# A change to a kernel

A Trainium2 kernel in Tile. Each change is traced through the code before it is run; then its result is given, and at the end why.

## The inputs

From the reference program:

~~~python
D_MODEL = 1024
BATCH = 1
SEQ = 512
DEPTH = 2
MEM_LEN = 256
HEAD_DIM = 64
N_CONV_GROUPS = 6
CONV_CH = N_CONV_GROUPS * HEAD_DIM
CONV_WIDTH = 31
N_Q_HEADS = 6
N_KV_HEADS = 2
SWA_Q = N_Q_HEADS * HEAD_DIM
SWA_KV = N_KV_HEADS * HEAD_DIM
WINDOW = 128
BLOCK = 128
N_MEM_HEADS = 4
MEM_W = N_MEM_HEADS * HEAD_DIM
D_MIX = CONV_CH + SWA_Q + MEM_W
D_IN = 2 * CONV_CH + SWA_Q + 2 * SWA_KV + MEM_W
D_FF = 2816
ROPE_THETA = 10000.0
EPS = 1e-6
kernel_name = "hymba_style_conformer_swa_memory_macaron"
_drawn_inputs = setup_inputs
def setup_inputs(seed: int = 0) -> dict:
    key = jax.random.key(seed)
    ks = iter(jax.random.split(key, 32))
    f32 = jnp.float32
    def w(shape, fan_in):
        return jax.random.normal(next(ks), shape, f32) * (fan_in ** -0.5)
    def gain(shape):
        return 1.0 + 0.02 * jax.random.normal(next(ks), shape, f32)
    def bias(shape):
        return 0.02 * jax.random.normal(next(ks), shape, f32)
    L = DEPTH
    x = jax.random.normal(next(ks), (BATCH, SEQ, D_MODEL), f32)
    mem = jax.random.normal(next(ks), (BATCH, MEM_LEN, D_MODEL), f32)
    positions = jnp.broadcast_to(jnp.arange(SEQ, dtype=jnp.int32)[None, :], (BATCH, SEQ))
    return {
        "x": x,
        "mem": mem,
        "positions": positions,
        "ffn1_norm": gain((L, D_MODEL)),
        "ffn1_w1": w((L, D_MODEL, D_FF), D_MODEL),
        "ffn1_w3": w((L, D_MODEL, D_FF), D_MODEL),
        "ffn1_w2": w((L, D_FF, D_MODEL), D_FF),
        "mix_norm": gain((L, D_MODEL)),
        "w_in": w((L, D_MODEL, D_IN), D_MODEL),
        "conv_w": w((L, CONV_WIDTH, CONV_CH), CONV_WIDTH),
        "conv_b": bias((L, CONV_CH)),
        "conv_ln_g": gain((L, CONV_CH)),
        "conv_ln_b": bias((L, CONV_CH)),
        "swa_q_norm": gain((L, HEAD_DIM)),
        "swa_k_norm": gain((L, HEAD_DIM)),
        "swa_sinks": jax.random.normal(next(ks), (L, N_Q_HEADS), f32),
        "mem_norm": gain((L, D_MODEL)),
        "w_mem_kv": w((L, D_MODEL, 2 * MEM_W), D_MODEL),
        "mem_q_norm": gain((L, HEAD_DIM)),
        "mem_k_norm": gain((L, HEAD_DIM)),
        "w_out": w((L, D_MIX, D_MODEL), D_MIX),
        "ffn2_norm": gain((L, D_MODEL)),
        "ffn2_w1": w((L, D_MODEL, D_FF), D_MODEL),
        "ffn2_w3": w((L, D_MODEL, D_FF), D_MODEL),
        "ffn2_w2": w((L, D_FF, D_MODEL), D_FF),
        "final_norm": gain((L, D_MODEL)),
    }
def setup_inputs(seed=0):
    import zlib
    import numpy as np
    out = dict(_drawn_inputs(seed))
    spreads = {}
    factors = {'ffn1_norm': 4.298,
     'mix_norm': 4.484,
     'conv_ln_g': 4.572,
     'conv_ln_b': 5.1,
     'swa_q_norm': 8.0,
     'swa_k_norm': 8.0,
     'swa_sinks': 27.8,
     'mem_norm': 8.0,
     'mem_q_norm': 8.0,
     'mem_k_norm': 8.0,
     'ffn2_norm': 5.182,
     'conv_b': 2.765}
    for name, (base, spread) in spreads.items():
        noise = np.random.default_rng([zlib.crc32(name.encode()), seed]).standard_normal(out[name].shape)
        drawn = base * np.exp(spread * noise) if base else spread * noise
        out[name] = __import__('jax').numpy.asarray(drawn.astype(out[name].dtype))
    for name, factor in factors.items():
        out[name] = (out[name] * factor).astype(out[name].dtype)
    return out
~~~

## The kernel

This version passes the check below. Lines that stand in the diff are not repeated here, as marked.

~~~python
import math
from contextlib import ExitStack
import numpy as np
import concourse.bass as bass
import concourse.tile as tile
from concourse import mybir
from concourse._compat import with_exitstack
F32 = mybir.dt.float32
F32R = mybir.dt.float32r
I32 = mybir.dt.int32
AF = mybir.ActivationFunctionType
ALU = mybir.AluOpType
AX = mybir.AxisListType
ALL = slice(None)
P = 128
D = 1024
S = 512
L = 2
MEM = 256
KD = D // P
NT = S // P
FF = 2816
NF = FF // P
QUARTERS = ((0, 6), (6, 6), (12, 5), (17, 5))
CC = 3
TAPS = 31
PAD = TAPS - 1
CCH = 384
NH = 6
NM = 4
HD = 64
EPS = 1e-6
NEG = -1e30
HEADS = (0, 3, 1, 4, 2, 5)
N_FFN1, N_MIX, N_FFN2, N_FIN, N_MEM = range(5)
UNIT = 1024
NC_SMALL = CC * TAPS + 3 * CC
# ... lines 38 to 43 stand in the diff
def parts(v):
    a = cut(v, 12)
    b = cut(v - a, 12)
    return a, b, float(np.float32(v - a - b))
@with_exitstack
def trunk(ctx: ExitStack, tc: tile.TileContext, xT, memT, pos, w1a, w3a, w2a, w1b, w3b, w2b,
          wconv, wqk, wvm, wmem, wout, gains, small, rows, consts, out):
    nc = tc.nc
    V, G, A, T = nc.vector, nc.gpsimd, nc.scalar, nc.tensor
    const = ctx.enter_context(tc.tile_pool(name="const", bufs=1))
# ... lines 54 to 60 stand in the diff
    def mm():
# ... lines 62 to 71 stand in the diff
    gn = const.tile([P, L, 5, KD], F32, name="gn")
    G.dma_start(gn, gains)
    cst = const.tile([P, P + 256 + 32], F32, name="cst")
    G.dma_start(cst, consts)
    ident = cst[:, 0:P]
    mask = cst[:, P : P + 256]
    invf = cst[:, P + 256 : P + 288]
    par = const.tile([P, L, NC_SMALL], F32, name="par")
    G.dma_start(par, small)
    rw = const.tile([P, L, ROW], F32, name="rw")
    G.dma_start(rw, rows)
    posi = const.tile([P, NT], I32, name="posi")
    G.dma_start(posi, pos)
    onesq = const.tile([P, P], F32, name="onesq")
    V.memset(onesq, 1.0)
    nhalf = const.tile([P, 8], F32, name="nhalf")
    V.memset(nhalf, -0.5)
    ypad = const.tile([P, CC, PAD + S], F32, name="ypad")
    G.memset(ypad[:, :, 0:PAD], 0.0)
    onec = onesq[:, 0:1]
    nsink = const.tile([P, L, NH], F32, name="nsink")
    V.tensor_scalar(out=nsink, in0=rw[:, :, 4 * HD : 4 * HD + NH], scalar1=-1.0, scalar2=None, op0=ALU.mult)
    def split(hi, lo, x, on):
        A.activation(hi, x, AF.Copy)
        on.tensor_tensor(out=lo, in0=x, in1=hi.bitcast(F32), op=ALU.subtract)
    def split_scaled(hi, lo, x, col):
        A.activation(hi, x, AF.Copy, scale=col)
        V.scalar_tensor_tensor(out=lo, in0=x, scalar=col, in1=hi.bitcast(F32), op0=ALU.mult, op1=ALU.subtract)
    def raw_tile(src, cols):
        raw = wst.tile([P, UNIT], F32, tag="raw", name="raw", bufs=3)
        nc.sync.dma_start(raw[:, 0:cols], src)
        return raw
    def pair():
        return (wst.tile([P, UNIT], F32R, tag="whi", name="whi"), wst.tile([P, UNIT], F32R, tag="wlo", name="wlo"))
    def weights(src, cols, on):
        raw = raw_tile(src, cols)
        hi, lo = pair()
        split(hi[:, 0:cols], lo[:, 0:cols], raw[:, 0:cols], on)
        return hi, lo
    def mm3(ps, a, b, first, last):
        T.matmul(ps, a[0], b[0], start=first, stop=False)
        T.matmul(ps, a[0], b[1], start=False, stop=False)
        T.matmul(ps, a[1], b[0], start=False, stop=last)
    def at(p, *idx):
        return tuple(x[idx] for x in p)
    def blk(k, n=P):
        return slice(k * n, (k + 1) * n)
    def project(ps, w, x):
        for k in range(KD):
            mm3(ps, at(w, ALL, blk(k)), at(x, ALL, k, ALL), k == 0, k == KD - 1)
    def rsq(v, n):
        r = sm(n, f"rsq{n}")
# ... lines 124 to 130 stand in the diff
    def rms_cols(acc, n, width):
        ss = col_sums(acc, n)
        v = sm(n, f"ms{n}")
# ... lines 134 to 140 stand in the diff
        T.matmul(pr, onesq, dg.rearrange("p t q -> p (t q)"), start=True, stop=True)
        R = res.tile([P, S], F32, tag=tag, name=tag)
        A.activation(R, pr, AF.Copy)
# ... lines 144 to 158 stand in the diff
        return (res.tile([P, KD, S], F32R, tag="xhi", name="xhi"), res.tile([P, KD, S], F32R, tag="xlo", name="xlo"))
    class Next:
        def __init__(self, gain, *stats):
            self.x, self.gain, self.stats = operand(), gain, stats
        def __call__(self, d):
            split_scaled(self.x[0][:, d, :], self.x[1][:, d, :], h[:, d, :], self.gain[:, d : d + 1])
            for s, scale in self.stats:
                s.add(h[:, d, :], 1.0 if scale is None else scale[:, d : d + 1])
    def ffn(l, w1, w3, w2, x, R, last, aside=None):
        def up(f):
            pp = []
            for w in (w1, w3):
# ... lines 171 to 181 stand in the diff
        g = {}
        for n, (f0, nf) in enumerate(QUARTERS):
            ahead = 1 if n + 1 < len(QUARTERS) else 0
            for f in range(f0, f0 + nf + ahead):
                if f not in g:
                    g[f] = up(f)
            for d in range(KD):
                w = weights(w2[l, d, :, f0 * P : (f0 + nf) * P], nf * P, V)
                ps = mm()
                for j in range(nf):
                    mm3(ps, at(w, ALL, blk(j)), g[f0 + j], j == 0, j == nf - 1)
                V.scalar_tensor_tensor(out=h[:, d, :], in0=ps, scalar=0.5, in1=h[:, d, :], op0=ALU.mult, op1=ALU.add)
                if not ahead:
# ... lines 195 to 202 stand in the diff
        a, a1, a0, k, r, q, z, ang = (x[:, blk(i)].rearrange("p (t e) -> p t e", t=NT) for x in (w1, w2) for i in range(4))
        def rnd(dst, src, mul):
            V.tensor_scalar(out=dst, in0=src, scalar1=mul, scalar2=MAGIC, op0=ALU.mult, op1=ALU.add)
            V.tensor_scalar(out=dst, in0=dst, scalar1=-MAGIC, scalar2=None, op0=ALU.add)
        def mad(dst, x, c, y):
            V.scalar_tensor_tensor(out=dst, in0=x, scalar=c, in1=y, op0=ALU.mult, op1=ALU.add)
        pf = sm(NT, "pf")
        V.tensor_copy(pf, posi)
        V.tensor_tensor(out=ang, in0=invf.unsqueeze(1).to_broadcast(n), in1=pf.unsqueeze(2).to_broadcast(n), op=ALU.mult)
        C = parts(PI2)
        rnd(a, ang, 1.0 / 4096)
        mad(r, a, -4096.0, ang)
        rnd(a1, a, 1.0 / 1024)
        mad(a0, a1, -1024.0, a)
        rnd(k, r, 1.0 / PI2)
        for c in C:
            mad(r, k, -c, r)
        for x, unit in ((a0, 4096.0), (a1, 4096.0 * 1024.0)):
            Q = parts(math.fmod(unit, PI2))
            rnd(k, x, math.fmod(unit, PI2) / PI2)
            V.tensor_scalar(out=q, in0=x, scalar1=Q[0], scalar2=None, op0=ALU.mult)
            mad(q, k, -C[0], q)
            for i in (1, 2):
                V.tensor_scalar(out=z, in0=x, scalar1=Q[i], scalar2=None, op0=ALU.mult)
                mad(z, k, -C[i], z)
                V.tensor_tensor(out=q, in0=q, in1=z, op=ALU.add)
            V.tensor_tensor(out=r, in0=r, in1=q, op=ALU.add)
        def fold(dst, shift):
            V.tensor_scalar(out=dst, in0=r, scalar1=shift, scalar2=None, op0=ALU.add)
            rnd(k, dst, 1.0 / PI2)
            for c in C:
                mad(dst, k, -c, dst)
# ... lines 235 to 244 stand in the diff
    vn = res.tile([P, NT, P], F32, name="vn")
    mz = res.tile([P, 2, 2, MEM], F32, name="mz")
    for i in range(2):
        G.memset(kz[blk(1 - i, HD), i, :], 0.0)
        G.memset(mz[blk(1 - i, HD), :, i, :], 0.0)
    mvn = res.tile([P, 2, 256], F32, name="mvn")
    cv = res.tile([P, CC, S], F32, name="cv")
# ... lines 252 to 270 stand in the diff
            T.transpose(pt[:, c, :], src[:, blk(c)], ident)
# ... lines 272 to 282 stand in the diff
            pp = []
            for i in range(2):
# ... lines 285 to 328 stand in the diff
                             accum_out=den[:, n : n + 1])
            pt = bank([P, 2, 2, P], "pt")
# ... lines 331 to 344 stand in the diff
                T.transpose(pt[:, c, :], z[:, blk(c)], ident)
            for c in range(c1 - c0):
                hi, lo = at(y[CC + c0 + c], ALL, blk(b))
                split(hi, lo, pt[:, c, :], V)
# ... lines 349 to 355 stand in the diff
                T.matmul(ps[:, :, 0:W], qT[:, c, blk(b)], kz[:, :, b0 * P : b0 * P + W], start=True, stop=True)
                for i in range(2):
                    n = 2 * c + i
                    V.tensor_tensor_reduce(out=ps[:, i, 0:W], in0=ps[:, i, 0:W], in1=mask[:, 256 - W : 256], scale=1.0,
                                           scalar=nsink[:, l, n : n + 1], op0=ALU.add, op1=ALU.min, accum_out=nm[:, n : n + 1])
                weighted(c, nk, ps, nm, den, lambda j, i: vn[:, b0 + j, blk(i, HD)], po)
            V.tensor_tensor(out=es, in0=sink, in1=nm, op=ALU.add)
            A.activation(es, es, AF.Exp)
            V.tensor_tensor(out=den, in0=den, in1=es, op=ALU.add)
# ... lines 365 to 371 stand in the diff
                T.matmul(ps, qmT[:, c, blk(b)], mz[:, c], start=True, stop=True)
                V.tensor_reduce(out=nm[:, 2 * c : 2 * c + 2], in_=ps, axis=AX.X, op=ALU.min)
# ... lines 374 to 436 stand in the diff
            ps = (mm, mm, *(lambda t=t: bank([P, S], t) for t in ("sc", "sc", "pt", "pt", "po", "po")))[d]()
            for n in range(5):
                mm3(ps, at(w, ALL, blk(n)), y[CC + n], n == 0, False)
            oo.append(ps)
        for d in range(KD):
            w = weights(wout[l, d, :, 0:CCH], CCH, G)
            for n in range(CC):
                mm3(oo[d], at(w, ALL, blk(n)), y[n], False, n == CC - 1)
            V.tensor_tensor(out=h[:, d, :], in0=oo[d], in1=h[:, d, :], op=ALU.add)
            last(d)
    st = Stat("st")
    nxt = Next(gn[:, 0, N_FFN1], (st, None))
    for d in range(KD):
        nxt(d)
    R = spread(rms_cols(st.acc, NT, D), "R")
    for l in range(L):
        x, st = nxt.x, Stat("st")
        nxt = None
        def into(gain, *stats):
            def last(d):
                nonlocal nxt
                if d == 0:
# ... lines 459 to 474 stand in the diff
        else:
            def last(d):
                st.add(h[:, d, :])
        ffn(l, w1b, w3b, w2b, nxt.x, R, last)
        rf = rms_cols(st.acc, NT, D)
        if st2:
            ss = col_sums(st2.acc, NT)
            v, r2 = sm(NT, "v2"), sm(NT, "r2")
            V.tensor_tensor(out=v, in0=rf, in1=rf, op=ALU.mult)
            V.tensor_tensor(out=v, in0=ss, in1=v, op=ALU.mult)
            V.tensor_scalar(out=v, in0=v, scalar1=1.0 / D, scalar2=EPS, op0=ALU.mult, op1=ALU.add)
            V.tensor_tensor(out=r2, in0=rsq(v, NT), in1=rf, op=ALU.mult)
            R = spread(r2, "R")
        RF = spread(rf, "RL")
        for d in range(KD):
            V.scalar_tensor_tensor(out=h[:, d, :], in0=h[:, d, :], scalar=gn[:, l, N_FIN, d : d + 1], in1=RF,
                                   op0=ALU.mult, op1=ALU.mult)
            if l + 1 == L:
                nc.sync.dma_start(out[:, d, :], h[:, d, :])
def _laid_out(i):
    f = lambda n: np.asarray(i[n])
    cols = lambda a: a.reshape(a.shape[:-1] + (-1, P))
    a = {}
    a["xT"] = f("x").reshape(S, KD, P).transpose(2, 1, 0)
    a["memT"] = f("mem").reshape(MEM, KD, P).transpose(2, 1, 0)
    a["pos"] = f("positions").reshape(NT, P).T
    for s, n in (("a", "ffn1"), ("b", "ffn2")):
        for w in ("1", "3"):
            a["w" + w + s] = f(n + "_w" + w).reshape(L, KD, P, NF, P).transpose(0, 3, 2, 1, 4).reshape(L, NF, P, D)
        a["w2" + s] = f(n + "_w2").reshape(L, NF, P, KD, P).transpose(0, 3, 2, 1, 4).reshape(L, KD, P, FF)
    w = f("w_in")
    o = np.cumsum([0, CCH, CCH, CCH, P, P, 256])
    ua, ug, q, k, v, qm = (w[:, :, o[n] : o[n + 1]] for n in range(6))
    a["wconv"] = np.stack([ua, ug]).reshape(2, L, KD, P, CC, P).transpose(1, 4, 0, 3, 2, 5).reshape(L, CC, 2, P, D)
    q = q.reshape(L, D, NH, HD)[:, :, list(HEADS)].reshape(L, D, CCH)
    def rows2(m):
        n = m.shape[-1]
        return m.reshape(L, 4, 2, P, n).transpose(0, 1, 3, 2, 4).reshape(L, 4, P, 2 * n)
    a["wqk"] = rows2(np.concatenate([q, k], -1))
    a["wvm"] = rows2(np.concatenate([qm, v], -1))
    a["wmem"] = rows2(f("w_mem_kv"))
    wo = f("w_out")
    sw = wo[:, CCH : 2 * CCH].reshape(L, NH, HD, D)[:, list(HEADS)].reshape(L, CCH, D)
    wo = np.concatenate([wo[:, :CCH], sw, wo[:, 2 * CCH :]], 1)
    a["wout"] = wo.reshape(L, KD, P, KD, P).transpose(0, 3, 2, 1, 4).reshape(L, KD, P, D)
    g = np.stack([f(n) for n in ("ffn1_norm", "mix_norm", "ffn2_norm", "final_norm", "mem_norm")], 1)
    a["gains"] = g.reshape(L, 5, KD, P).transpose(3, 0, 1, 2)
    c3 = lambda n: f(n).reshape(L, CC, P).transpose(2, 0, 1)
    cw = f("conv_w").reshape(L, TAPS, CC, P).transpose(3, 0, 2, 1).reshape(P, L, CC * TAPS)
    a["small"] = np.concatenate([cw, c3("conv_b"), c3("conv_ln_g"), c3("conv_ln_b")], -1)
    r = np.concatenate([f("swa_q_norm"), f("swa_k_norm"), f("mem_q_norm"), f("mem_k_norm"), f("swa_sinks")[:, list(HEADS)]], -1)
    a["rows"] = np.broadcast_to(r, (P, L, ROW))
    qi, kj = np.arange(P)[:, None] + P, np.arange(2 * P)[None]
    band = (qi - kj >= 0) & (qi - kj < P)
    invf = (10000.0 ** (-np.arange(0, HD, 2) / HD)).astype(np.float32)
    a["consts"] = np.concatenate([np.eye(P), np.where(band, 0.0, -NEG), np.broadcast_to(invf, (P, 32))], 1).astype(np.float32)
    return {n: np.ascontiguousarray(v) for n, v in a.items()}
def kernel(**inputs):
    import concourse.bacc as bacc
    from concourse.bass_utils import run_bass_kernel_spmd
    nc = bacc.Bacc("TRN2", target_bir_lowering=False, num_devices=1)
    laid = _laid_out(inputs)
    args = {n: nc.dram_tensor(f"in_{n}", a.shape, mybir.dt.from_np(a.dtype), kind="ExternalInput").ap() for n, a in laid.items()}
    out = nc.dram_tensor("out_0", (P, KD, S), F32, kind="ExternalOutput").ap()
    with tile.TileContext(nc, schedule_with_timeline_sim=True) as tc:
        trunk(tc, out=out, **args)
    r = run_bass_kernel_spmd(nc, [{f"in_{n}": a for n, a in laid.items()}], core_ids=[0])
    got = r.results[0]["out_0"]
    return np.ascontiguousarray(got.transpose(2, 1, 0)).reshape(1, S, D)
~~~

## The check

Each version is built for the chip and then run in the instruction-level simulator with its race detector on. The run must end, and the outputs must be finite and agree with the reference within bounds. A version can fail by a data race, a semaphore race, a deadlock, NaN or inf, wrong values, a read of memory that it has not written, or a refusal by the build. The simulator fills memory that was never written with NaN and refuses most reads of bytes that still belong to an earlier tile. Tile gives a tile its slot at its first write; tiles of one tag take their slots in the order in which the code first writes them, while other ready work may be reordered; a deadlock over slots is found when the kernel is built.

## Change 1, to the kernel above

~~~diff
--- before.py
+++ after.py
@@ -38,6 +38,8 @@
 ROW = 4 * HD + NH
 PI2 = 2.0 * math.pi
 MAGIC = 12582912.0
+POOL_TAPS = 0
+ORDER = "c0 q v w0 r0 w1 r1 w2 r2 w3 r3 c1 c2 t0 t1 t2 s"
 def cut(v, bits):
     m, e = math.frexp(v)
     return math.ldexp(math.floor(m * 2**bits), e - bits)
@@ -54,7 +56,7 @@
     res = ctx.enter_context(tc.tile_pool(name="res", bufs=1))
     wst = ctx.enter_context(tc.tile_pool(name="wst", bufs=4))
     gp = ctx.enter_context(tc.tile_pool(name="gp", bufs=8))
-    tmp = ctx.enter_context(tc.tile_pool(name="tmp", bufs=8))
+    tmp = ctx.enter_context(tc.tile_pool(name="tmp", bufs=4))
     sml = ctx.enter_context(tc.tile_pool(name="sml", bufs=4))
     ps_mm = ctx.enter_context(tc.tile_pool(name="ps_mm", bufs=2, space=bass.MemoryType.PSUM))
     ps_ax = ctx.enter_context(tc.tile_pool(name="ps_ax", bufs=2, space=bass.MemoryType.PSUM))
@@ -62,10 +64,10 @@
         return ps_mm.tile([P, S], F32, tag="mm", name="mm")
     def bank(shape, tag):
         return ps_ax.tile(shape, F32, tag=tag, name=tag)
-    def tm(name):
-        return tmp.tile([P, S], F32, tag="t", name=name)
-    def sm(n, tag):
-        return sml.tile([P, n], F32, tag=tag, name=tag)
+    def tm(name, tag="t", bufs=None):
+        return tmp.tile([P, S], F32, tag=tag, name=name, **({"bufs": bufs} if bufs else {}))
+    def sm(n, name, tag="s", bufs=12):
+        return sml.tile([P, 8], F32, tag=tag, name=name, bufs=bufs)[:, 0:n]
     h = res.tile([P, KD, S], F32, name="h")
     for k in range(0, KD, 2):
         A.dma_start(h[:, k : k + 2, :], xT[:, k : k + 2, :])
@@ -124,7 +126,7 @@
         G.tensor_tensor(out=r, in0=v, in1=nhalf[:, 0:n], op=ALU.pow)
         return r
     def col_sums(acc, n):
-        ss = bank([P, 4], "po")
+        ss = bank([P, 4], "pt")
         for t in range(n):
             T.matmul(ss[:, t : t + 1], acc[:, blk(t)], onec, start=True, stop=True)
         return ss
@@ -134,7 +136,7 @@
         V.tensor_scalar(out=v, in0=ss[:, 0:n], scalar1=1.0 / width, scalar2=EPS, op0=ALU.mult, op1=ALU.add)
         return rsq(v, n)
     def spread(r, tag):
-        dg = tm("dg").rearrange("p (t q) -> p t q", t=NT)
+        dg = tm("dg", "sq", 2).rearrange("p (t q) -> p t q", t=NT)
         V.tensor_tensor(out=dg, in0=ident.unsqueeze(1).to_broadcast([P, NT, P]),
                         in1=r.unsqueeze(2).to_broadcast([P, NT, P]), op=ALU.mult)
         pr = bank([P, S], "sc")
@@ -144,15 +146,13 @@
         return R
     class Stat:
         def __init__(self, tag, n=S):
-            self.acc = res.tile([P, S], F32, tag=tag, name=tag)[:, 0:n]
-            self.first = True
-            self.n = n
+            self.acc, self.tag, self.n = None, tag, n
         def add(self, src, scale=1.0):
-            if self.first:
+            if self.acc is None:
+                self.acc = res.tile([P, S], F32, tag=self.tag, name=self.tag)[:, 0 : self.n]
                 A.activation(self.acc, src, AF.Square, scale=scale)
-                self.first = False
                 return
-            sq = tm("sq")[:, 0 : self.n]
+            sq = tm("sq", "sq", 2)[:, 0 : self.n]
             A.activation(sq, src, AF.Square, scale=scale)
             V.tensor_tensor(out=self.acc, in0=self.acc, in1=sq, op=ALU.add)
     def operand():
@@ -171,11 +171,11 @@
                 ps = mm()
                 project(ps, weights(w[l, f], 1024, V), x)
                 pp.append(ps)
-            u, s, w, g = (tm(n) for n in ("u", "s", "w", "g"))
+            u, g = tm("u", "pr", 3), tm("g")
             V.tensor_tensor(out=u, in0=pp[0], in1=R, op=ALU.mult)
-            A.activation(s, u, AF.Silu)
-            V.tensor_tensor(out=w, in0=pp[1], in1=R, op=ALU.mult)
-            V.tensor_tensor(out=g, in0=s, in1=w, op=ALU.mult)
+            A.activation(u, u, AF.Silu)
+            V.tensor_tensor(out=g, in0=pp[1], in1=R, op=ALU.mult)
+            V.tensor_tensor(out=g, in0=g, in1=u, op=ALU.mult)
             hi, lo = gp.tile([P, S], F32R, tag="ghi", name="ghi"), gp.tile([P, S], F32R, tag="glo", name="glo")
             split(hi, lo, g, V)
             return hi, lo
@@ -195,8 +195,8 @@
                     last(d)
             if aside and not n:
                 aside()
-    cs = const.tile([P, NT, 2, 32], F32, name="cs")
-    sn = const.tile([P, NT, 2, 32], F32, name="sn")
+    cs = const.tile([P, NT, 32], F32, name="cs")
+    sn = const.tile([P, NT, 32], F32, name="sn")
     def rope_tables():
         n = [P, NT, 32]
         w1, w2 = tm("rope1"), tm("rope2")
@@ -235,10 +235,8 @@
             V.tensor_scalar(out=dst, in0=dst, scalar1=3.1415925, scalar2=-3.1415925, op0=ALU.min, op1=ALU.max)
         fold(q, 0.0)
         fold(z, math.pi / 2)
-        A.activation(sn[:, :, 1, :], q, AF.Sin)
-        A.activation(cs[:, :, 0, :], z, AF.Sin)
-        A.activation(cs[:, :, 1, :], z, AF.Sin)
-        V.tensor_scalar(out=sn[:, :, 0, :], in0=sn[:, :, 1, :], scalar1=-1.0, scalar2=None, op0=ALU.mult)
+        A.activation(sn, q, AF.Sin)
+        A.activation(cs, z, AF.Sin)
     qT = res.tile([P, CC, S], F32, name="qT")
     kz = res.tile([P, 2, S], F32, name="kz")
     qmT = res.tile([P, 2, S], F32, name="qmT")
@@ -252,19 +250,29 @@
     rmem = const.tile([P, 2], F32, name="rmem")
     def heads(x):
         return x.rearrange("p (h e) -> p h e", e=HD)
-    def over_heads(row, n):
-        return row.unsqueeze(1).to_broadcast([P, n, HD])
-    def head_norm(src, n, gains_):
-        sq = tm("hsq")[:, 0 : n * HD]
-        A.activation(sq, src, AF.Square)
+    def head_scale(ps, col, n):
+        sq = tm("hsq", "sq", 2)[:, 0 : n * HD]
+        A.activation(sq, ps, AF.Square, scale=col)
         ss, v = sm(n, f"hs{n}"), sm(n, f"hv{n}")
         V.tensor_reduce(out=ss, in_=heads(sq), axis=AX.X, op=ALU.add)
         V.tensor_scalar(out=v, in0=ss, scalar1=1.0 / HD, scalar2=EPS, op0=ALU.mult, op1=ALU.add)
-        r = rsq(v, n)
-        V.tensor_tensor(out=heads(src), in0=heads(src), in1=r.unsqueeze(2).to_broadcast([P, n, HD]), op=ALU.mult)
-        for a, m, row in gains_:
-            x = heads(src[:, a * HD : (a + m) * HD])
-            V.tensor_tensor(out=x, in0=x, in1=over_heads(row, m), op=ALU.mult)
+        return rsq(v, n)
+    def per_head(x, r, n):
+        V.tensor_tensor(out=heads(x), in0=heads(x), in1=r.unsqueeze(2).to_broadcast([P, n, HD]), op=ALU.mult)
+    def row(l, i):
+        return rw[:, l, i * HD : (i + 1) * HD]
+    cg = res.tile([P, NT, 2, 2, 32], F32, name="cg")
+    sg = res.tile([P, NT, 2, 2, 32], F32, name="sg")
+    gmem = const.tile([P, HD], F32, name="gmem")
+    def tables(l):
+        n = [P, NT, 2, 32]
+        for i in range(2):
+            g = row(l, i).rearrange("p (s e) -> p s e", s=2)
+            V.tensor_tensor(out=cg[:, :, i], in0=cs.unsqueeze(2).to_broadcast(n), in1=g.unsqueeze(1).to_broadcast(n), op=ALU.mult)
+            for half, sign in ((0, -1.0), (1, 1.0)):
+                V.scalar_tensor_tensor(out=sg[:, :, i, half], in0=sn, scalar=sign,
+                                       in1=g[:, 1 - half : 2 - half, :].to_broadcast([P, NT, 32]), op0=ALU.mult, op1=ALU.mult)
+        V.tensor_tensor(out=gmem, in0=row(l, 2), in1=row(l, 3), op=ALU.mult)
     def to_columns(dst, src, n):
         pt = bank([P, n, P], "pt")
         for c in range(n):
@@ -272,11 +280,46 @@
         if dst is not None:
             A.activation(dst, pt[:, 0 : dst.shape[1], :], AF.Copy)
         return pt
+    def memory(l):
+        st = Stat("st", MEM) if l == 0 else None
+        pp = [bank([P, S], "po") for _ in range(2)]
+        for i in range(2):
+            raw = raw_tile(memT[:, 4 * i : 4 * i + 4, :], 1024)
+            m = pair()
+            for k in range(4):
+                c = blk(k, MEM)
+                split_scaled(m[0][:, c], m[1][:, c], raw[:, c], gn[:, l, N_MEM, 4 * i + k : 4 * i + k + 1])
+                if st:
+                    st.add(raw[:, c])
+            for n in range(2):
+                w = weights(wmem[l, 2 * i + n], 1024, V)
+                for t in range(2):
+                    for j in range(2):
+                        k = 2 * n + j
+                        mm3(pp[t], at(m, ALL, slice(k * MEM + t * P, k * MEM + t * P + P)), at(w, ALL, blk(j, 512)),
+                            not i and not k, i == 1 and k == 3)
+        if st:
+            V.tensor_copy(rmem, rms_cols(st.acc, 2, D))
+        for t in range(2):
+            A.activation(mvn[:, t, :], pp[t][:, 256:512], AF.Copy, scale=rmem[:, t : t + 1])
+            q = tm("mk")[:, 0:256]
+            A.activation(q, pp[t][:, 0:256], AF.Copy, scale=rmem[:, t : t + 1])
+            r = head_scale(pp[t][:, 0:256], rmem[:, t : t + 1], NM)
+            per_head(q, r, NM)
+            V.tensor_tensor(out=heads(q), in0=heads(q), in1=gmem.unsqueeze(1).to_broadcast([P, NM, HD]), op=ALU.mult)
+            pt = to_columns(None, q, 2)
+            for i in range(2):
+                e = blk(i, HD)
+                A.activation(mz[e, :, i, blk(t)], pt[e], AF.Copy, scale=-(HD**-0.5))
+    def prepare(l):
+        if l == 0:
+            rope_tables()
+        tables(l)
+        memory(l)
     def mixer(l, x, R, rc, last):
         o = CC * TAPS
         conv_w = par[:, l, 0:o].rearrange("p (c j) -> p c j", c=CC)
         conv_b, ln_g, ln_b = (par[:, l, o + i * CC : o + (i + 1) * CC] for i in range(3))
-        gq, gk, gmq, gmk = (rw[:, l, i * HD : (i + 1) * HD] for i in range(4))
         sink = rw[:, l, 4 * HD : 4 * HD + NH]
         y = [(gp.tile([P, S], F32R, tag="ghi", name="yhi"), gp.tile([P, S], F32R, tag="glo", name="ylo")) for _ in range(KD)]
         def conv_in(c):
@@ -285,44 +328,49 @@
                 ps = mm()
                 project(ps, weights(wconv[l, c, i], 1024, G), x)
                 pp.append(ps)
-            u, w, s = (tm(n) for n in ("cu", "cw", "cs"))
+            u, s = ypad[:, c, PAD:], tm("gate", "cv", 2)
             V.tensor_tensor(out=u, in0=pp[0], in1=R, op=ALU.mult)
-            V.tensor_tensor(out=w, in0=pp[1], in1=R, op=ALU.mult)
-            A.activation(s, w, AF.Sigmoid)
-            V.tensor_tensor(out=ypad[:, c, PAD:], in0=u, in1=s, op=ALU.mult)
-        conv_in(0)
-        ww = [weights(wqk[l, i], 1024, G) for i in range(4)]
-        for t in range(NT):
-            ps = mm()
-            for k in range(KD):
-                mm3(ps, at(x, ALL, k, blk(t)), at(ww[k // 2], ALL, blk(k % 2, 512)), k == 0, k == KD - 1)
-            q = tm("q")
-            A.activation(q, ps, AF.Copy, scale=rc[:, t : t + 1])
-            head_norm(q, 8, ((0, NH, gq), (NH, 2, gk)))
-            q2, q3 = tm("q2"), tm("q3")
-            qv, q2v = (z.rearrange("p (h s e) -> p h s e", s=2, e=32) for z in (q, q2))
-            for i in range(2):
-                G.tensor_tensor(out=q2v[:, :, i, :], in0=qv[:, :, 1 - i, :],
-                                in1=sn[:, t, i, :].unsqueeze(1).to_broadcast([P, 8, 32]), op=ALU.mult)
-            V.tensor_tensor(out=heads(q3), in0=heads(q), in1=over_heads(cs[:, t].rearrange("p s e -> p (s e)"), 8), op=ALU.mult)
-            V.tensor_tensor(out=q3, in0=q3, in1=q2, op=ALU.add)
-            pt = to_columns(qT[:, :, blk(t)], q3, 4)
-            for i in range(2):
-                e = blk(i, HD)
-                A.activation(kz[e, i, blk(t)], pt[e, CC, :], AF.Copy, scale=-(HD**-0.5))
-        ww = [weights(wvm[l, i], 768, G) for i in range(4)]
-        for t in range(NT):
-            ps = mm()
-            for k in range(KD):
-                mm3(ps[:, 0:CCH], at(x, ALL, k, blk(t)), at(ww[k // 2], ALL, blk(k % 2, CCH)), k == 0, k == KD - 1)
-            A.activation(vn[:, t, :], ps[:, 256:CCH], AF.Copy, scale=rc[:, t : t + 1])
-            q = tm("mq")[:, 0:256]
-            A.activation(q, ps[:, 0:256], AF.Copy, scale=rc[:, t : t + 1])
-            head_norm(q, NM, ((0, NM, gmq),))
-            to_columns(qmT[:, :, blk(t)], q, 2)
-        yn = [tmp.tile([P, 640], F32, tag="yn", name="yn", bufs=4) for _ in range(NT)]
+            V.tensor_tensor(out=s, in0=pp[1], in1=R, op=ALU.mult)
+            A.activation(s, s, AF.Sigmoid)
+            V.tensor_tensor(out=u, in0=u, in1=s, op=ALU.mult)
+        def queries():
+            ww = [weights(wqk[l, i], 1024, G) for i in range(4)]
+            for t in range(NT):
+                ps = mm()
+                for k in range(KD):
+                    mm3(ps, at(x, ALL, k, blk(t)), at(ww[k // 2], ALL, blk(k % 2, 512)), k == 0, k == KD - 1)
+                q = tm("q")
+                A.activation(q, ps, AF.Copy, scale=rc[:, t : t + 1])
+                r = head_scale(ps, rc[:, t : t + 1], 8)
+                q2 = tm("q2")
+                qv, q2v = (z.rearrange("p (h s e) -> p h s e", s=2, e=32) for z in (q, q2))
+                for i, (h0, n) in enumerate(((0, NH), (NH, 2))):
+                    for half in range(2):
+                        G.tensor_tensor(out=q2v[:, h0 : h0 + n, half, :], in0=qv[:, h0 : h0 + n, 1 - half, :],
+                                        in1=sg[:, t, i, half].unsqueeze(1).to_broadcast([P, n, 32]), op=ALU.mult)
+                for i, (h0, n) in enumerate(((0, NH), (NH, 2))):
+                    z = heads(q)[:, h0 : h0 + n, :]
+                    V.tensor_tensor(out=z, in0=z, in1=cg[:, t, i].rearrange("p s e -> p (s e)").unsqueeze(1).to_broadcast([P, n, HD]),
+                                    op=ALU.mult)
+                V.tensor_tensor(out=q, in0=q, in1=q2, op=ALU.add)
+                per_head(q, r, 8)
+                pt = to_columns(qT[:, :, blk(t)], q, 4)
+                for i in range(2):
+                    e = blk(i, HD)
+                    A.activation(kz[e, i, blk(t)], pt[e, CC, :], AF.Copy, scale=-(HD**-0.5))
+        def values():
+            ww = [weights(wvm[l, i], 768, G) for i in range(4)]
+            for t in range(NT):
+                ps = mm()
+                for k in range(KD):
+                    mm3(ps[:, 0:CCH], at(x, ALL, k, blk(t)), at(ww[k // 2], ALL, blk(k % 2, CCH)), k == 0, k == KD - 1)
+                A.activation(vn[:, t, :], ps[:, 256:CCH], AF.Copy, scale=rc[:, t : t + 1])
+                q = tm("mq")[:, 0:256]
+                A.activation(q, ps[:, 0:256], AF.Copy, scale=rc[:, t : t + 1])
+                per_head(q, head_scale(ps[:, 0:256], rc[:, t : t + 1], NM), NM)
+                to_columns(qmT[:, :, blk(t)], q, 2)
         def weighted(c, nk, scores, nm, den, values, po):
-            pr = tm("pr").rearrange("p (i k) -> p i k", i=2)
+            pr = tm("pr", "pr", 3).rearrange("p (i k) -> p i k", i=2)
             for i in range(2):
                 n = 2 * c + i
                 A.activation(pr[:, i, 0 : nk * P], scores[:, i, 0 : nk * P], AF.Exp, bias=nm[:, n : n + 1], scale=-1.0,
@@ -331,14 +379,14 @@
             for i in range(2):
                 for j in range(nk):
                     T.transpose(pt[:, i, j, :], pr[:, i, blk(j)], ident)
-            ptb = tm("ptb").rearrange("p (i j q) -> p i j q", i=2, j=2)
+            ptb = tm("ptb", "ptb", 2).rearrange("p (i j q) -> p i j q", i=2, j=2)
             A.activation(ptb[:, :, 0:nk, :], pt[:, :, 0:nk, :], AF.Copy)
             for i in range(2):
                 for j in range(nk):
                     T.matmul(po[:, 2 * c + i, :], ptb[:, i, j, :], values(j, i), start=(j == 0), stop=(j == nk - 1))
         def attended(b, c0, c1, po, rd):
             n = 2 * (c1 - c0)
-            z = yn[b][:, c0 * P : c1 * P]
+            z = tmp.tile([P, (c1 - c0) * P], F32, tag=f"yn{c0}", name="yn", bufs=2)
             V.tensor_tensor(out=heads(z), in0=po, in1=rd.unsqueeze(2).to_broadcast([P, n, HD]), op=ALU.mult)
             pt = bank([P, c1 - c0, P], "pt")
             for c in range(c1 - c0):
@@ -349,7 +397,7 @@
         def window(b):
             nk = 2 if b else 1
             b0, W = b - nk + 1, nk * P
-            nm, es, den, rd = (sm(NH, f"a{n}") for n in range(4))
+            nm, es, den, rd = (sm(NH, f"a{n}", "a", 16) for n in range(4))
             po = bank([P, NH, HD], "po")
             for c in range(CC):
                 ps = bank([P, 2, 256], "sc")
@@ -365,7 +413,7 @@
             V.reciprocal(rd, den)
             attended(b, 0, CC, po, rd)
         def recall(b):
-            nm, den, rd = (sm(NM, f"m{n}") for n in range(3))
+            nm, den, rd = (sm(NM, f"m{n}", "a", 16) for n in range(3))
             po = bank([P, NM, HD], "po")
             for c in range(2):
                 ps = bank([P, 2, 256], "sc")
@@ -374,63 +422,43 @@
                 weighted(c, 2, ps, nm, den, lambda j, i: mvn[:, j, blk(2 * c + i, HD)], po)
             V.reciprocal(rd, den)
             attended(b, CC, CC + 2, po, rd)
-        for b in range(NT):
-            window(b)
-        conv_in(1)
-        ms = []
-        st = Stat("st", MEM) if l == 0 else None
-        for i in range(2):
-            raw = raw_tile(memT[:, 4 * i : 4 * i + 4, :], 1024)
-            p = pair()
-            for k in range(4):
-                c = blk(k, MEM)
-                split_scaled(p[0][:, c], p[1][:, c], raw[:, c], gn[:, l, N_MEM, 4 * i + k : 4 * i + k + 1])
-                if st:
-                    st.add(raw[:, c])
-            ms.append(p)
-        if st:
-            V.tensor_copy(rmem, rms_cols(st.acc, 2, D))
-        pp = [mm(), mm()]
-        for i in range(4):
-            w = weights(wmem[l, i], 1024, G)
-            for t in range(2):
-                for j in range(2):
-                    k = 2 * i + j
-                    c = (k % 4) * MEM + t * P
-                    mm3(pp[t], at(ms[k // 4], ALL, slice(c, c + P)), at(w, ALL, blk(j, 512)), k == 0, k == KD - 1)
-        for t in range(2):
-            A.activation(mvn[:, t, :], pp[t][:, 256:512], AF.Copy, scale=rmem[:, t : t + 1])
-            q = tm("mk")[:, 0:256]
-            A.activation(q, pp[t][:, 0:256], AF.Copy, scale=rmem[:, t : t + 1])
-            head_norm(q, NM, ((0, NM, gmk),))
-            pt = to_columns(None, q, 2)
-            for i in range(2):
-                e = blk(i, HD)
-                A.activation(mz[e, :, i, blk(t)], pt[e], AF.Copy, scale=-(HD**-0.5))
-        conv_in(2)
-        for b in range(NT):
-            recall(b)
-        for c in range(CC):
-            V.tensor_scalar(out=cv[:, c, :], in0=ypad[:, c, PAD : PAD + S], scalar1=conv_w[:, c, PAD : PAD + 1],
-                            scalar2=conv_b[:, c : c + 1], op0=ALU.mult, op1=ALU.add)
-            for j in range(PAD):
-                V.scalar_tensor_tensor(out=cv[:, c, :], in0=ypad[:, c, j : j + S], scalar=conv_w[:, c, j : j + 1],
-                                       in1=cv[:, c, :], op0=ALU.mult, op1=ALU.add)
-        s1 = tm("ln1")
-        G.tensor_tensor(out=s1, in0=cv[:, 0, :], in1=cv[:, 1, :], op=ALU.add)
-        G.tensor_tensor(out=s1, in0=s1, in1=cv[:, 2, :], op=ALU.add)
-        pm = bank([P, S], "sc")
-        T.matmul(pm, onesq, s1, start=True, stop=True)
-        st = Stat("st")
-        for c in range(CC):
-            V.scalar_tensor_tensor(out=cv[:, c, :], in0=pm, scalar=-1.0 / CCH, in1=cv[:, c, :], op0=ALU.mult, op1=ALU.add)
-            st.add(cv[:, c, :])
-        RL = spread(rms_cols(st.acc, NT, CCH), "RL")
-        for c in range(CC):
-            z, s = tm("lnz"), tm("lns")
-            V.tensor_tensor(out=z, in0=cv[:, c, :], in1=RL, op=ALU.mult)
-            A.activation(s, z, AF.Silu, scale=ln_g[:, c : c + 1], bias=ln_b[:, c : c + 1])
-            split(y[c][0], y[c][1], s, V)
+        def taps(c):
+            def at_tap(j):
+                return ypad[:, c, j : j + S], conv_w[:, c, j : j + 1]
+            first = TAPS - POOL_TAPS
+            y_, w_ = at_tap(0)
+            V.tensor_scalar(out=cv[:, c, :], in0=y_, scalar1=w_, scalar2=conv_b[:, c : c + 1], op0=ALU.mult, op1=ALU.add)
+            for j in range(1, first):
+                y_, w_ = at_tap(j)
+                V.scalar_tensor_tensor(out=cv[:, c, :], in0=y_, scalar=w_, in1=cv[:, c, :], op0=ALU.mult, op1=ALU.add)
+            if POOL_TAPS:
+                acc = tm("tap", "cv", 2)
+                for j in range(first, TAPS):
+                    y_, w_ = at_tap(j)
+                    z = acc if j == first else tm("tap2", "tap2", 1)
+                    G.tensor_scalar(out=z, in0=y_, scalar1=w_, scalar2=None, op0=ALU.mult)
+                    if j > first:
+                        G.tensor_tensor(out=acc, in0=acc, in1=z, op=ALU.add)
+                V.tensor_tensor(out=cv[:, c, :], in0=cv[:, c, :], in1=acc, op=ALU.add)
+        def swish():
+            s1 = tm("ln1", "cv", 2)
+            G.tensor_tensor(out=s1, in0=cv[:, 0, :], in1=cv[:, 1, :], op=ALU.add)
+            G.tensor_tensor(out=s1, in0=s1, in1=cv[:, 2, :], op=ALU.add)
+            pm = bank([P, S], "sc")
+            T.matmul(pm, onesq, s1, start=True, stop=True)
+            st = Stat("st")
+            for c in range(CC):
+                V.scalar_tensor_tensor(out=cv[:, c, :], in0=pm, scalar=-1.0 / CCH, in1=cv[:, c, :], op0=ALU.mult, op1=ALU.add)
+                st.add(cv[:, c, :])
+            RL = spread(rms_cols(st.acc, NT, CCH), "RL")
+            for c in range(CC):
+                s = tm("swish", "cv", 2)
+                V.tensor_tensor(out=s, in0=cv[:, c, :], in1=RL, op=ALU.mult)
+                A.activation(s, s, AF.Silu, scale=ln_g[:, c : c + 1], bias=ln_b[:, c : c + 1])
+                split(y[c][0], y[c][1], s, V)
+        for step in ORDER.split():
+            f = {"c": conv_in, "q": queries, "v": values, "w": window, "r": recall, "t": taps, "s": swish}[step[0]]
+            f(*map(int, step[1:]))
         oo = []
         for d in range(KD):
             w = weights(wout[l, d, :, CCH:], 640, G)
@@ -459,16 +487,16 @@
                     nxt = Next(gain, *stats)
                 nxt(d)
             return last
-        ffn(l, w1a, w3a, w2a, x, R, into(gn[:, l, N_MIX], (st, None)), None if l else rope_tables)
+        ffn(l, w1a, w3a, w2a, x, R, into(gn[:, l, N_MIX], (st, None)), lambda: prepare(l))
         rc = const.tile([P, NT], F32, tag="rc", name="rc")
         V.tensor_copy(rc, rms_cols(st.acc, NT, D))
         R = spread(rc, "R")
-        st = Stat("st2")
+        st = Stat("st")
         mixer(l, nxt.x, R, rc, into(gn[:, l, N_FFN2], (st, None)))
         R = spread(rms_cols(st.acc, NT, D), "R")
         st, st2 = Stat("st"), None
         if l + 1 < L:
-            st2 = Stat("st2")
+            st2 = Stat("RL")
             gg = const.tile([P, KD], F32, name="gg")
             V.tensor_tensor(out=gg, in0=gn[:, l, N_FIN, :], in1=gn[:, l + 1, N_FFN1, :], op=ALU.mult)
             last = into(gg, (st, None), (st2, gn[:, l, N_FIN]))
~~~

### Trace

1. Hunks, in diff order.
   - `POOL_TAPS = 0` and the `ORDER` string are new.
   - `tmp` goes from 8 to 4 bufs. `tm` gains tag and bufs arguments. `sm` now draws 8-wide tiles from tag "s" (12) or "a" (16).
   - `col_sums` moves from PSUM tag "po" to "pt". `spread`'s `dg` goes to "sq".
   - `Stat` allocates `acc` at its first `add`.
   - `up` uses two temporaries, `u` on "pr" and `g` on "t".
   - `cs` and `sn` shrink to `[P, NT, 32]`. New `cg`, `sg`, `gmem` are filled by `tables`.
   - `head_norm` becomes `head_scale` plus `per_head`.
   - `memory` moves out of the mixer into `prepare`, run as `aside` of the first ffn, on two "po" banks.
   - `conv_in` works in `ypad`. Queries rotate with gain-laden tables. `yn` tiles are now made in `attended`, one per call. `taps` and `swish` run by `ORDER`.
   - The mixer output statistic takes tag "st", and the second statistic takes "RL".

2. `sm` and `tm` callers. `sm(n, f"rsq{n}")`, `sm(n, f"ms{n}")` and `sm(NT, "pf")` pass a name second, which still fits. The widest n is 8, equal to the tile. Does any point keep more live tiles than slots? The "s" peak is `rf`, `v` and one `rsq`, 3 of 12. "a" holds 4 per window or 3 per recall, out of 16. "t" holds `q` and `q2`, or the two rope tiles, out of 4. "sq", "cv", "pr" and "ptb" hold one at a time in code order. No tile waits on a later tile of its own tag.

3. Tag "st", which has one slot. Could the outer `Stat("st")` made at the top of the layer hold the slot while `memory(0)` wants it? `self.acc, self.tag, self.n = None, tag, n` allocates nothing. The `aside` fires at `not n`, after quarter 0; memory's `acc` is read last in `col_sums`. The outer `acc` is first written in quarter 3 by `last(0)`. In the mixer, swish's `acc` ends at `rms_cols(st.acc, NT, CCH)`, before `last(0)` writes the next one. The lazy allocation closes it.

4. Tag "RL". In layer 0, swish's `RL` is read until c = 2, then `st2.acc` is first written in ffn2's last quarter. Its last reader is `col_sums(st2.acc, NT)`, and `RF = spread(rf, "RL")` writes afterwards. The live ranges are disjoint.

5. PSUM. Banks are 2 "mm" plus 2 each of "sc", "pt", "po", which makes 8. `memory` holds both "po" across both i trips. For l = 0 it calls `rms_cols` in between; had `col_sums` stayed on "po" it would need a third, but `ss = bank([P, 4], "pt")` avoids that. `to_columns` uses "pt". The `oo` list takes all eight in the mixer, and nothing in its loops asks for another; `last(d)` touches SBUF only.

6. Memory matmul indices. Weight block `2 * i + n`, half j, covers contraction chunk 4i + 2n + j. The operand holds chunk `4 * i + k` with k = 2n + j. First trip: i=0, k=0 starts. Middle: i=1, n=0, j=0 uses block 2 and chunk 4, with start False. Last: i=1, k=3 stops. The two groups sit in different banks, so one's start cannot clear the other's written bits; the Trainium skill's PSUM page limits the clearing to the bank of the output. The `m` pair plus one weight pair use 2 of 4 slots, and `raw` has 3.

7. `rmem` at l = 1. It is written only when `st` exists at l = 0, and the memory input is the same for both layers with the gain applied separately, so the value stays right. `mz`, `mvn` and `gmem` for l = 1 are written after layer 0's recalls in code order, and Tile tracks that write-after-read. The zero halves of `mz` were set once and are never overwritten.

8. Rotation algebra. Is half 0 equal to x0·g0·cos − x1·g1·sin? `cg[s]` is cos·g[s]; `sg[0]` takes sign −1 and `g[:, 1:2]`, `sg[1]` takes +1 and `g[:, 0:1]`. `q2v[..., half, :]` reads `1 - half` with `sg[:, t, i, half]`. It matches. The norm factor is per head and per row, so multiplying by `r` after rotation commutes. `head_scale` squares `ps` with scale `rc`, the same value as `q`. Index i=0 covers heads 0–5 with the q gain, i=1 heads 6–7 with the k gain. The memory gains are folded as `row(l, 2) * row(l, 3)` on the key side, which the dot product permits.

9. Who writes `cs`, `sn` before `tables`? `prepare(0)` calls `rope_tables()` first, whose `A.activation(sn, q, AF.Sin)` and the `cs` line fill all of both. Shapes: `cs.unsqueeze(2)` broadcasts to `[P, 4, 2, 32]`, three free dims, and `g.unsqueeze(1)` likewise. The skill's scalar-operand page names three 3-D patterns for a tensor-tensor form, so three free dims fit. GpSimd's operands `q`, `sg`, `q2` are all SBUF.

10. In-place changes. GpSimd reads `q` before VectorE overwrites it, in code order; tracked by Tile. `conv_in` writes `ypad[:, c, PAD:]` whole before `taps(c)` reads it; the pad columns stay 0. With `first = 31`, taps are 0, then 1 to 30: all 31, bias once. `r0` follows `w0`; `mz` and `mvn` exist already. The y tiles number 8 for 8 slots.

11. SBUF space, in bytes per partition, rounded to 32.
    - wst: 3·4096 + 8·4096 = 45056.
    - gp: 16·2048 = 32768.
    - res: h 16384, x pair 32768, qT 6144, kz 4096, qmT 4096, vn 2048, mz 4096, mvn 2048, cv 6144, R, RL and st 6144, cg and sg 4096, which is 88064.
    - tmp: t 8192, sq 4096, pr 6144, cv 4096, ptb 4096, yn0 3072, yn3 2048, which is 31744.
    - const: gn 320, cst 1664, par 832, rw 2112, posi 32, onesq 512, nhalf 32, ypad 6528, nsink 64, cs and sn 1024, rmem 32, gmem 256, rc 32, gg 32, which is 13472.
    - sml: 28·32 = 896.

    The total is 212000. The Trainium skill's SBUF page gives about 208 KiB usable, 212992. It fits with 992 bytes left; `tap2` is never created with `POOL_TAPS` 0.

12. Weighing. No live count exceeds its slots, the algebra holds, and every moved read has an earlier writer. The riskiest access is `memory`'s early use of tag "st" and both "po" banks, closed by the lazy `acc` and by `col_sums` on "pt". The thin space margin is the remaining doubt. The forecast is a pass.

Verdict before the run: it passes the check (chance of passing: 85 in 100).

### Result

The version passed the check.

## Why change 1 passed

A near version deadlocked:

~~~text
DeadlockException: Deadlock detected!
Tile po_1069 (needed by I-1070, InstMatmult from kernel.py::131) is waiting for a slot of tag 'po' (without tag= or offset=, a tile's tag is its name) of pool 'ps_ax' (bufs=2); all of that tag's slots are held by po_948, po_949.
Tile mm_1257 (needed by I-1264, InstMatmult from kernel.py::114) is waiting for a slot of tag 'mm' (without tag= or offset=, a tile's tag is its name) of pool 'ps_mm' (bufs=2); all of that tag's slots are held by mm_1144, mm_1216.
[cut]
~~~

From that version to this one:

~~~diff
--- before.py
+++ after.py
@@ -127,5 +127,5 @@
         return r
     def col_sums(acc, n):
-        ss = bank([P, 4], "po")
+        ss = bank([P, 4], "pt")
         for t in range(n):
             T.matmul(ss[:, t : t + 1], acc[:, blk(t)], onec, start=True, stop=True)
~~~

The riskiest place is `memory(0)`. It opens `pp = [bank([P, S], "po") for _ in range(2)]` and its matmuls write both tiles before it calls `rms_cols`, so both slots of PSUM tag "po" are taken. They are freed only after the copies, which use `scale=rmem[:, t : t + 1]`. Before those copies, `V.tensor_copy(rmem, rms_cols(st.acc, 2, D))` needs a PSUM tile in `col_sums`.

In this version that tile is `ss = bank([P, 4], "pt")`, and `memory` opens no "pt" tile until `to_columns`, so `ss` gets a slot, `rmem` is written and the "po" tiles drain.

The near version asks for "po" there. Its message says po_1069, needed by I-1070, waits while po_948 and po_949 hold all slots. The message does not say which calls made those two; they are very likely the `pp` pair. The readers of `pp` wait for `rmem`, `rmem` waits for `ss`, and `ss` waits for `pp`. The "mm" line is likely a consequence, but the message is cut.

The deciding rule comes from the message: one of a tag's `bufs=2` slots must free before a third tile is written. The earlier passing kernel kept `col_sums` on "po" safely, because its memory projection used `mm()` and ran `rms_cols` before opening `pp`.

On a chip. No chip run of this version is shown, and a pass in the simulator leaves that open.

The trace in hindsight. Step 5 decided it: it named the third "po" tile that the near version's run then showed.

Step 3 is false in "The lazy allocation closes it", which step 12 repeats. A tile takes its slot at its first write, so an eager `tile()` call would not hold tag "st" either. What closes it is the order of writes: memory's accumulator is written and read after quarter 0, while the outer one is first written in quarter 3.

The space sum recounts to 212000 bytes, about 800 under the about 212,800 usable, and the pass settles that doubt for the build. Step 9's three free dimensions rested on a guess about "3-D patterns"; the build accepted them.

To carry over. When a helper that takes a PSUM tile is called between opening and draining other PSUM tiles, count the slots of its tag already held, and check whether the holders' readers need the helper's result.
